# Top-k selection: scratch tiles and a per-head loop reworked around the constants' PSUM bank

A Trainium2 kernel in raw Bass, reviewed for correctness before it was run.

## The reference

~~~python
import jax
import jax.numpy as jnp
from jax import lax
import numpy as np
D_MODEL = 1024
BATCH = 1
SEQ = 512
DEPTH = 1
ATT_HEADS = 8
ATT_KV_HEADS = 2
ATT_HEAD_DIM = 64
ATT_GROUP = ATT_HEADS // ATT_KV_HEADS
ATT_WIDTH = ATT_HEADS * ATT_HEAD_DIM
ATT_KV_WIDTH = ATT_KV_HEADS * ATT_HEAD_DIM
WINDOW = 128
ATT_BLOCK = 128
DN_HEADS = 4
DN_HEAD_DIM = 128
DN_WIDTH = DN_HEADS * DN_HEAD_DIM
CONV_WIDTH = 4
DN_CHUNK = 64
D_MIX = ATT_WIDTH + DN_WIDTH
IN_SPLITS = (ATT_WIDTH, ATT_KV_WIDTH, ATT_KV_WIDTH, 3 * DN_WIDTH, DN_HEADS, DN_HEADS, DN_WIDTH)
D_IN_PROJ = ATT_WIDTH + 2 * ATT_KV_WIDTH + 4 * DN_WIDTH + 2 * DN_HEADS
PEER_HEADS = 8
N_KEYS = 128
N_EXPERTS = N_KEYS * N_KEYS
PEER_QDIM = 128
PEER_HALF = PEER_QDIM // 2
PEER_TOPK = 16
PEER_TOKEN_BLOCK = 128
EPS = 1e-6
kernel_name = "hybrid_swa_sink_gdn_peer_block"
def rms_norm(x, g):
    xf = x.astype(jnp.float32)
    y = xf * lax.rsqrt(jnp.mean(xf * xf, axis=-1, keepdims=True) + EPS)
    return (y * g.astype(jnp.float32)).astype(x.dtype)
def l2norm(x):
    return x * lax.rsqrt(jnp.sum(x * x, axis=-1, keepdims=True) + EPS)
def sliding_window_sink_attention(q, k, v, sinks):
    B, S = q.shape[0], q.shape[1]
    nb = S // ATT_BLOCK
    f32 = jnp.float32
    qb = q.reshape(B, nb, ATT_BLOCK, ATT_KV_HEADS, ATT_GROUP, ATT_HEAD_DIM).astype(f32)
    def band(t):
        tb = t.reshape(B, nb, ATT_BLOCK, ATT_KV_HEADS, ATT_HEAD_DIM).astype(f32)
        prev = jnp.pad(tb[:, :-1], ((0, 0), (1, 0), (0, 0), (0, 0), (0, 0)))
        return jnp.concatenate([prev, tb], axis=2)
    kb, vb = band(k), band(v)
    s = jnp.einsum('bnqhgd,bnkhd->bnhgqk', qb, kb) * (ATT_HEAD_DIM ** -0.5)
    qi = jnp.arange(ATT_BLOCK)[:, None]
    kj = jnp.arange(2 * ATT_BLOCK)[None, :]
    rel = qi + ATT_BLOCK - kj
    in_window = (rel >= 0) & (rel < WINDOW)
    key_exists = (jnp.arange(nb)[:, None, None] > 0) | (kj[None] >= ATT_BLOCK)
    mask = in_window[None] & key_exists
    s = jnp.where(mask[None, :, None, None], s, -jnp.inf)
    sink = sinks.astype(f32).reshape(ATT_KV_HEADS, ATT_GROUP)[None, None, :, :, None, None]
    m = jnp.maximum(jnp.max(s, axis=-1, keepdims=True), sink)
    p = jnp.exp(s - m)
    denom = jnp.sum(p, axis=-1, keepdims=True) + jnp.exp(sink - m)
    o = jnp.einsum('bnhgqk,bnkhd->bnqhgd', p / denom, vb)
    return o.reshape(B, S, ATT_WIDTH)
def causal_conv_silu(x, w):
    S = x.shape[1]
    xp = jnp.pad(x, ((0, 0), (CONV_WIDTH - 1, 0), (0, 0)))
    y = sum(xp[:, j:j + S] * w[j] for j in range(CONV_WIDTH))
    return jax.nn.silu(y)
def gated_delta_rule(q, k, v, g, beta):
    B, S, H, D = q.shape
    C = DN_CHUNK
    nc = S // C
    f32 = jnp.float32
    def chunks(t):
        return t.reshape(B, nc, C, H, D).transpose(0, 3, 1, 2, 4)
    q, k, v = chunks(q), chunks(k), chunks(v)
    g = g.reshape(B, nc, C, H).transpose(0, 3, 1, 2)
    beta = beta.reshape(B, nc, C, H).transpose(0, 3, 1, 2)
    gc = jnp.cumsum(g, axis=-1)
    causal = jnp.tril(jnp.ones((C, C), dtype=bool))
    strict = jnp.tril(jnp.ones((C, C), dtype=bool), k=-1)
    diff = gc[..., :, None] - gc[..., None, :]
    decay_mat = jnp.where(causal, jnp.exp(jnp.where(causal, diff, 0.0)), 0.0)
    kb = k * beta[..., None]
    m_low = jnp.where(strict, jnp.einsum('bhncd,bhnjd->bhncj', kb, k) * decay_mat, 0.0)
    a_mat = m_low + jnp.eye(C, dtype=f32)
    rhs = jnp.concatenate([v * beta[..., None], kb * jnp.exp(gc)[..., None]], axis=-1)
    sol = lax.linalg.triangular_solve(a_mat, rhs, left_side=True, lower=True, unit_diagonal=True)
    u, w = sol[..., :D], sol[..., D:]
    qk = jnp.where(causal, jnp.einsum('bhncd,bhnjd->bhncj', q, k) * decay_mat, 0.0)
    q_dec = q * jnp.exp(gc)[..., None]
    k_dec = k * jnp.exp(gc[..., -1:] - gc)[..., None]
    chunk_decay = jnp.exp(gc[..., -1])
    def step(state, inp):
        u_c, w_c, qk_c, qd_c, kd_c, cd_c = inp
        v_new = u_c - jnp.einsum('bhcd,bhde->bhce', w_c, state)
        o_c = jnp.einsum('bhcd,bhde->bhce', qd_c, state) + jnp.einsum('bhcj,bhje->bhce', qk_c, v_new)
        state = state * cd_c[..., None, None] + jnp.einsum('bhcd,bhce->bhde', kd_c, v_new)
        return state, o_c
    xs = tuple(jnp.moveaxis(t, 2, 0) for t in (u, w, qk, q_dec, k_dec, chunk_decay))
    init = jnp.zeros((B, H, D, D), dtype=f32)
    _, o = lax.scan(step, init, xs)
    return o.transpose(1, 0, 3, 2, 4).reshape(B, S, H, D)
def peer(xn, w_q, sub_keys, u_tab, v_tab):
    B, S, D = xn.shape
    T = B * S
    xt = xn.reshape(T, D)
    q = (xt @ w_q).reshape(T, PEER_HEADS, 2, PEER_HALF)
    s = jnp.einsum('thpc,hpnc->thpn', q, sub_keys)
    s_top, i_top = lax.top_k(s, PEER_TOPK)
    cand_s = (s_top[:, :, 0, :, None] + s_top[:, :, 1, None, :]).reshape(T, PEER_HEADS, PEER_TOPK * PEER_TOPK)
    cand_i = (i_top[:, :, 0, :, None] * N_KEYS + i_top[:, :, 1, None, :]).reshape(T, PEER_HEADS, PEER_TOPK * PEER_TOPK)
    best_s, pos = lax.top_k(cand_s, PEER_TOPK)
    idx = jnp.take_along_axis(cand_i, pos, axis=-1)
    gate = jax.nn.softmax(best_s.astype(jnp.float32), axis=-1).astype(xn.dtype)
    nblk = T // PEER_TOKEN_BLOCK
    hk = PEER_HEADS * PEER_TOPK
    def block(args):
        xb, ib, gb = args
        act = jax.nn.gelu(jnp.einsum('tkd,td->tk', u_tab[ib], xb), approximate=False)
        return jnp.einsum('tk,tkd->td', act * gb, v_tab[ib])
    out = lax.map(block, (xt.reshape(nblk, PEER_TOKEN_BLOCK, D),
                          idx.reshape(nblk, PEER_TOKEN_BLOCK, hk),
                          gate.reshape(nblk, PEER_TOKEN_BLOCK, hk)))
    return out.reshape(B, S, D)
def hybrid_layer(h, norm_mix_g, w_in, att_q_norm_g, att_k_norm_g, att_sinks, att_out_norm_g,
                 dn_conv_w, dn_a_log, dn_dt_bias, dn_out_norm_g, w_out, norm_ffn_g,
                 peer_w_q, peer_sub_keys, peer_u, peer_v):
    B, S, _ = h.shape
    f32 = jnp.float32
    xn = rms_norm(h, norm_mix_g)
    proj = xn @ w_in
    offs = []
    acc = 0
    for width in IN_SPLITS[:-1]:
        acc += width
        offs.append(acc)
    q_a, k_a, v_a, qkv_d, a_d, b_d, z_d = jnp.split(proj, offs, axis=-1)
    q_a = rms_norm(q_a.reshape(B, S, ATT_HEADS, ATT_HEAD_DIM), att_q_norm_g)
    k_a = rms_norm(k_a.reshape(B, S, ATT_KV_HEADS, ATT_HEAD_DIM), att_k_norm_g)
    v_a = v_a.reshape(B, S, ATT_KV_HEADS, ATT_HEAD_DIM)
    att = sliding_window_sink_attention(q_a, k_a, v_a, att_sinks).astype(h.dtype)
    att = rms_norm(att, att_out_norm_g)
    qkv = causal_conv_silu(qkv_d.astype(f32), dn_conv_w.astype(f32))
    q_d, k_d, v_d = jnp.split(qkv, 3, axis=-1)
    shp = (B, S, DN_HEADS, DN_HEAD_DIM)
    q_d = l2norm(q_d.reshape(shp)) * (DN_HEAD_DIM ** -0.5)
    k_d = l2norm(k_d.reshape(shp))
    v_d = v_d.reshape(shp)
    g = -jnp.exp(dn_a_log.astype(f32)) * jax.nn.softplus(a_d.astype(f32) + dn_dt_bias.astype(f32))
    beta = jax.nn.sigmoid(b_d.astype(f32))
    o = gated_delta_rule(q_d, k_d, v_d, g, beta)
    o = rms_norm(o, dn_out_norm_g) * jax.nn.silu(z_d.astype(f32).reshape(shp))
    dn = o.reshape(B, S, DN_WIDTH).astype(h.dtype)
    h = h + jnp.concatenate([att, dn], axis=-1) @ w_out
    h = h + peer(rms_norm(h, norm_ffn_g), peer_w_q, peer_sub_keys, peer_u, peer_v)
    return h
def setup_inputs(seed: int = 0) -> dict:
    key = jax.random.key(seed)
    ks = jax.random.split(key, 20)
    L = DEPTH
    nrm = jax.random.normal
    dt = jnp.exp(jax.random.uniform(ks[9], (L, DN_HEADS), minval=jnp.log(1e-3), maxval=jnp.log(1e-1)))
    return {
        "x": nrm(ks[0], (BATCH, SEQ, D_MODEL), jnp.float32),
        "norm_mix_g": 1.0 + 0.02 * nrm(ks[1], (L, D_MODEL), jnp.float32),
        "w_in": nrm(ks[2], (L, D_MODEL, D_IN_PROJ), jnp.float32) * D_MODEL ** -0.5,
        "att_q_norm_g": 1.0 + 0.02 * nrm(ks[3], (L, ATT_HEAD_DIM), jnp.float32),
        "att_k_norm_g": 1.0 + 0.02 * nrm(ks[4], (L, ATT_HEAD_DIM), jnp.float32),
        "att_sinks": nrm(ks[5], (L, ATT_HEADS), jnp.float32),
        "att_out_norm_g": 1.0 + 0.02 * nrm(ks[6], (L, ATT_WIDTH), jnp.float32),
        "dn_conv_w": nrm(ks[7], (L, CONV_WIDTH, 3 * DN_WIDTH), jnp.float32) * CONV_WIDTH ** -0.5,
        "dn_a_log": jnp.log(jax.random.uniform(ks[8], (L, DN_HEADS), minval=1.0, maxval=16.0)),
        "dn_dt_bias": dt + jnp.log(-jnp.expm1(-dt)),
        "dn_out_norm_g": 1.0 + 0.02 * nrm(ks[10], (L, DN_HEAD_DIM), jnp.float32),
        "w_out": nrm(ks[11], (L, D_MIX, D_MODEL), jnp.float32) * D_MIX ** -0.5,
        "norm_ffn_g": 1.0 + 0.02 * nrm(ks[12], (L, D_MODEL), jnp.float32),
        "peer_w_q": nrm(ks[13], (L, D_MODEL, PEER_HEADS * PEER_QDIM), jnp.float32) * D_MODEL ** -0.5,
        "peer_sub_keys": nrm(ks[14], (L, PEER_HEADS, 2, N_KEYS, PEER_HALF), jnp.float32) * PEER_HALF ** -0.5,
        "peer_u": nrm(ks[15], (L, N_EXPERTS, D_MODEL), jnp.float32) * D_MODEL ** -0.5,
        "peer_v": nrm(ks[16], (L, N_EXPERTS, D_MODEL), jnp.float32) * D_MODEL ** -0.5,
    }
def reference(x, norm_mix_g, w_in, att_q_norm_g, att_k_norm_g, att_sinks, att_out_norm_g,
              dn_conv_w, dn_a_log, dn_dt_bias, dn_out_norm_g, w_out, norm_ffn_g,
              peer_w_q, peer_sub_keys, peer_u, peer_v):
    h = x
    for l in range(DEPTH):
        h = hybrid_layer(h, norm_mix_g[l], w_in[l], att_q_norm_g[l], att_k_norm_g[l], att_sinks[l],
                         att_out_norm_g[l], dn_conv_w[l], dn_a_log[l], dn_dt_bias[l], dn_out_norm_g[l],
                         w_out[l], norm_ffn_g[l], peer_w_q[l], peer_sub_keys[l], peer_u[l], peer_v[l])
    return h
_drawn_inputs = setup_inputs
def setup_inputs(seed=0):
    import zlib
    import numpy as np
    out = dict(_drawn_inputs(seed))
    spreads = {}
    factors = {'att_q_norm_g': 4.441,
     'att_k_norm_g': 5.587,
     'att_sinks': 3.416,
     'att_out_norm_g': 4.938,
     'dn_out_norm_g': 7.314,
     'norm_ffn_g': 8.0,
     'peer_w_q': 4.865,
     'peer_sub_keys': 4.872,
     'peer_u': 5.362,
     'peer_v': 4.868}
    for name, (base, spread) in spreads.items():
        noise = np.random.default_rng([zlib.crc32(name.encode()), seed]).standard_normal(out[name].shape)
        drawn = base * np.exp(spread * noise) if base else spread * noise
        out[name] = jnp.asarray(drawn.astype(out[name].dtype))
    for name, factor in factors.items():
        out[name] = (out[name] * factor).astype(out[name].dtype)
    return out
~~~

## The kernel before

This version passed the check below.

Parts that the change does not touch are left out, as marked.

~~~python
from contextlib import ExitStack
import concourse.bass as bass
from concourse import mybir
P = 128
T = 512
TB = T // P
D = 1024
KD = D // P
EPS = 1e-6
HD = 64
NH = 8
NKV = 2
GRP = NH // NKV
ATT = NH * HD
KVW = NKV * HD
DH = 128
DN = 4
DNW = DN * DH
TAPS = 4
CH = 64
CT = 3 * DN
W_TOK = ATT + 2 * KVW
# ... lines 23 to 25 left out
W_END = W_Z0 + DNW
PH = 8
NK = 128
HALF = 64
TOPK = 16
HA = PH * TOPK
PAIRS = [(0, 1, 16), (1, 1, 8), (2, 1, 5), (3, 1, 4), (4, 1, 3), (5, 3, 2), (8, 8, 1)]
NPAIR = sum(r * w for _, r, w in PAIRS)
GT = 4
NG = NK // GT
EARLY = 104
NU = 4
TD = T - P
NS = 64
NR = P // NS
TU = TD - NS
CHOICE = [1, 2, 3, 0]
GRP4 = 2
AHEAD = 5
GJ = 2 * GT
BIG = 3.0e38
# ... lines 47 to 49 left out
ALU = mybir.AluOpType
ACT = mybir.ActivationFunctionType
AX = mybir.AxisListType.X
# ... lines 53 to 154 left out
def input_projection(nc, m, ps, sem, x, norm_mix_g, w_in, conv_w, a_log, dt_bias, q_norm_g, k_norm_g):
    NCONV = 6
# ... lines 157 to 159 left out
    NC_ = len(cols)
# ... lines 161 to 205 left out
    with ExitStack() as ctx:
# ... lines 207 to 232 left out
        with nc.Block() as block:
# ... lines 234 to 378 left out
            def _(dve):
                link = chain(dve, *m.own["dve"])
                def split_w(n):
                    dve.wait_ge(w_hi, n + 1)
                    w = cols[order[n]][1]
                    nc.vector.tensor_tensor(wl[:, n % 2, :, 0:w], wraw[:, n % 2, :, 0:w],
                                            wh[:, n % 2, :, 0:w].bitcast(F32), ALU.subtract).then_inc(w_lo, 1)
                def x_low(b):
                    for half in range(2):
# ... lines 388 to 390 left out
                        nc.vector.tensor_tensor(xl[v], banks.bank(g)[:].rearrange("p (k t) -> p k t", k=4),
                                                xh[v].bitcast(F32), ALU.subtract).then_inc(banks.taken["dve"], 1)
                def x_norm(b):
                    dve.wait_ge(scale, b + 1)
# ... lines 395 to 409 left out
                for n, c in enumerate(order):
# ... lines 411 to 448 left out
                    if n == 8:
                        banks.wait_taken(dve, ("tokens", KV, TB - 1))
                        for b in range(TB):
# ... lines 452 to 456 left out
                            nc.vector.tensor_reduce(ssa[:, b, :], junk[:, 0:ATT + KVW].rearrange(
                                "p (h d) -> p h d", d=HD), AX, ALU.add).then_inc(att_sq, 1)
                    if n == 9:
                        dve.wait_ge(att_pow, 1)
# ... lines 461 to 473 left out
                for b in range(TB):
                    banks.wait_full(dve, ("attq", b))
                    nc.vector.tensor_scalar(m.attqT[:, :, b * P:(b + 1) * P],
                                            banks.bank(("attq", b))[:].rearrange("p (g t) -> p g t", g=GRP),
                                            HD ** -0.5, None, ALU.mult).then_inc(banks.taken["dve"], 1)
                    banks.wait_full(dve, ("attk", b))
                    nc.vector.tensor_copy(m.attkT[:, b * P:(b + 1) * P],
                                          banks.bank(("attk", b))[:, 0:P]).then_inc(banks.taken["dve"], 1)
            @block.tensor
            def _(pe):
# ... lines 484 to 521 left out
                for n, c in enumerate(order):
# ... lines 523 to 531 left out
                    elif n:
                        for b in range(TB):
                            tokens(n, b)
                    if at(n, 2) is not None:
                        tok_turn(at(n, 2))
                    if n in (8, 9):
# ... lines 538 to 555 left out
def prepare_mixers(nc, m, ps, sem, sinks, att_out_g, w_att_in, w_out):
# ... lines 557 to 575 left out
    LV = range(1, 6)
# ... lines 577 to 589 left out
    with ExitStack() as ctx:
# ... lines 591 to 600 left out
        XT, WT = dec, decT
# ... lines 602 to 611 left out
        with nc.Block() as block:
# ... lines 613 to 793 left out
            def _(pool):
# ... lines 795 to 799 left out
                for b in range(TB):
# ... lines 801 to 806 left out
                    nc.gpsimd.affine_select(out=dec[:, b], in_=dec[:, b], compare_op=ALU.is_gt, fill=0.0, base=0,
                                            pattern=[[0, DN], [-1, P]], channel_multiplier=1).then_inc(strict, 1)
                    nc.gpsimd.affine_select(out=decT[:, b], in_=decT[:, b], compare_op=ALU.is_ge, fill=0.0, base=0,
                                            pattern=[[0, DN], [1, P]], channel_multiplier=-1).then_inc(strict, 1)
                for l in range(1, 6):
# ... lines 812 to 824 left out
            def _(dve):
                link = chain(dve, *m.own["dve"])
                def att_max(b):
# ... lines 828 to 839 left out
                    dve.wait_ge(sc_out, 4 * b + 4)
                    link(nc.vector.tensor_reduce(mx[:, b, :], sc[:, :, lo:], AX, ALU.max))
                    nc.vector.tensor_scalar(nm[:, b, :], mx[:, b, :], -1.0, None, ALU.mult).then_inc(negm, 1)
                def att_out(b):
                    dve.wait_ge(prob, NH * (b + 1))
                    link(nc.vector.reciprocal(den[:, b, :], den[:, b, :]))
                    dve.wait_ge(pv_done, b + 1)
                    nc.vector.tensor_tensor(ao[:].rearrange("p (h d) -> p h d", d=HD),
# ... lines 848 to 858 left out
                link(nc.vector.tensor_copy(gc[:], g2))
                nc.vector.tensor_scalar(ngc[:], gc[:, 0], -1.0, None, ALU.mult)
                nc.vector.tensor_tensor(gc[:, 1], gc[:, 1], gc[:, 0], ALU.subtract).then_inc(cols, 1)
                dve.wait_ge(col_exp, 1)
                nc.vector.tensor_tensor(bec[:], m.beta[:], egc[:, 0], ALU.mult).then_inc(banks.taken["dve"], 1)
# ... lines 864 to 872 left out
                def start(b):
                    dve.wait_ge(level_0_in, b + 1)
                    nc.vector.tensor_tensor(X[:, b], idb, lev[:, 0, b], ALU.subtract).then_inc(x0, 1)
                    banks.wait_full(dve, ("B0T", b))
                    nc.vector.scalar_tensor_tensor(XT[:, b], h4(banks.bank(("B0T", b))[:]), -1.0, idb,
# ... lines 878 to 896 left out
                for l in LV:
                    for b in range(TB):
                        banks.wait_full(dve, ("ZT", b, l))
                        if l < 5:
                            nc.vector.tensor_tensor(X[:, b], X[:, b], h4(banks.bank(("Z", b, l))[:]),
                                                    ALU.subtract).then_inc(banks.taken["dve"], 1)
                        nc.vector.tensor_tensor(XT[:, b], XT[:, b], h4(banks.bank(("ZT", b, l))[:]),
                                                ALU.subtract).then_inc(banks.taken["dve"], 1)
                    if l >= 3:
                        att_norm(l - 3)
# ... lines 907 to 922 left out
def recurrence(nc, m, ps, sem, wa_in, w_out_in, w_q_in, w_out, w_q, dn_out_g, x):
    NC = T // CH
    KA = ATT // P
# ... lines 926 to 931 left out
    FIRST_C, IN_WS = 1, 3
# ... lines 933 to 940 left out
    with ExitStack() as ctx:
        sb = m.mem.local(ctx)
        S = sb("state", [P, 2, DN, P])
# ... lines 944 to 956 left out
        with nc.Block() as block:
# ... lines 958 to 1019 left out
            def _(dve):
# ... lines 1021 to 1024 left out
                def o_sum(b):
                    dve.wait_ge(o_sq, b + 1)
                    nc.vector.tensor_reduce(oss[:, b, :], r4(osq[:]), AX, ALU.add).then_inc(o_ss, 1)
                def o_norm(b):
                    dve.wait_ge(o_pow, b + 1)
# ... lines 1030 to 1032 left out
                def att_low(b):
                    g = ("attT", b)
                    dve.wait_ge(att_hi, b + 1)
                    nc.vector.tensor_tensor(atl[:, :, b * P:(b + 1) * P], k4(banks.bank(g)[:]),
                                            ath[:, :, b * P:(b + 1) * P].bitcast(F32),
                                            ALU.subtract).then_inc(banks.taken["dve"], 1)
                def w_low(i):
                    dve.wait_ge(wa_hi, i + 1)
                    for k in range(KA):
                        nc.vector.tensor_tensor(wal[:, i, k, :], m.w_raw[i][:, k, :], wah[:, i, k, :].bitcast(F32),
                                                ALU.subtract).then_inc(wa_lo, 1)
                def add_x(n):
                    half, b = groups[n][1:]
# ... lines 1046 to 1049 left out
                for c in range(NC):
                    b, q = c // 2, c % 2
                    r = slice(q * CH, (q + 1) * CH)
                    if c:
                        dve.wait_ge(ws_done, c)
                        if c >= 2:
                            dve.wait_ge(o_done, c - 1)
                        nc.vector.tensor_tensor(vnew[r], m.u[r, b], r4(bX[q][:])[r], ALU.subtract).then_inc(v_new, 1)
                    if c == 1:
                        dve.wait_ge(dg_in, 16)
# ... lines 1060 to 1094 left out
                    pool.wait_ge(o_ss, b + 1)
                    link(nc.gpsimd.tensor_scalar(oss[:, b, :], oss[:, b, :], 1.0 / DH, EPS, ALU.mult, ALU.add))
                    nc.gpsimd.tensor_tensor(oss[:, b, :], oss[:, b, :], m.neg_half[:, 0:1].broadcast_to([P, DN]),
                                            ALU.pow).then_inc(o_pow, 1)
            @block.scalar
            def _(act):
                for tb in range(TB):
                    g = ("attT", tb)
                    banks.wait_full(act, g)
                    nc.scalar.activation(ath[:, :, tb * P:(tb + 1) * P], k4(banks.bank(g)[:]),
                                         ACT.Copy).then_inc(att_hi, 1)
                for i in range(2):
                    act.wait_ge(wa_in[i], 16)
                    nc.scalar.activation(wah[:, i], m.w_raw[i][:, 0:KA], ACT.Copy).then_inc(wa_hi, 1)
                for c in range(NC):
                    b, q = c // 2, c % 2
                    r = slice(q * CH, (q + 1) * CH)
                    if c:
                        act.wait_ge(ws_done, c)
                        nc.scalar.activation(ot[r, b, :], bX[q][(1 - q) * CH:(2 - q) * CH, :],
                                             ACT.Copy).then_inc(o_state, 1)
                    if q == 1:
                        act.wait_ge(o_out, c + 1)
                        if b:
                            act.wait_ge(o_ss, b)
                        nc.scalar.activation(osq[:], ot[:, b, :], ACT.Square).then_inc(o_sq, 1)
class Selection:
    PARTS = 13
    def __init__(self, nc, sem, own, mem, scores, sgate, sidx):
        self.nc, self.scores, self.sgate, self.sidx = nc, scores, sgate, sidx
        self.links, self.linked = own
        self.subbed, self.exped, self.pairs_ready, self.consts, self.chosen_0 = (sem(n) for n in (
            "rt_subtracted", "rt_exps", "rt_pairs", "rt_consts", "rt_chosen_0"))
        at = [0]
        mem.take("selection", [P, 3 * D])
        self.iota_made = mem.take("rt_iota_row", [P, NK])
        def part_of(name, shape, dt=F32):
            t = mem.over(name, shape, "selection", dt, 4 * at[0])
            n = 1
            for w in shape[1:]:
                n *= w
            at[0] += n
            return t
        self.top = part_of("top", [P, 2, PH, TOPK])
        self.idx = part_of("top_index", [P, 2, PH, TOPK], U32)
        self.idxf = part_of("top_index_f", [P, 2, PH, TOPK])
        self.cand = part_of("sums", [P, PH, NPAIR])
        self.best = part_of("best", [P, PH, TOPK])
        self.pos = part_of("best_place", [P, PH, TOPK], U32)
        self.posf = part_of("best_place_f", [P, PH, TOPK])
        self.packed = part_of("packed", [P, HA])
        self.words = part_of("packed_words", [P, HA], U32)
        self.words2 = part_of("packed_low", [P, HA], U32)
        self.column = part_of("pair_column", [P, HA])
        self.small = part_of("rt_small", [P, 3, HA])
        self.zsum = part_of("rt_z", [P, PH])
        self.row0_made = part_of("row_starts", [P, TOPK])
        self.rowd = part_of("row_lengths", [P, TOPK])
        self.moved = part_of("shared_index_moved", [P, P], U32)
        assert at[0] <= 3 * D
        self.wide = mem.over("selectors", [P, HA, TOPK], "mix", F32, 4 * D)
    def link(self, dve):
        return chain(dve, self.links, self.linked)
    def place_constants(self, dve, bank):
        link = self.link(dve)
        self.iota, self.row0 = bank[:, 0:NK], bank[:, NK:NK + TOPK]
        self.step = bank[:, 256:512].rearrange("p (q h a) -> p q h a", q=2, h=PH)
        link(self.nc.vector.tensor_copy(self.iota, self.iota_made[:]))
        link(self.nc.vector.tensor_copy(self.row0, self.row0_made[:]))
    def rows(self, off, r, w):
        return self.cand[:, :, off:off + r * w].rearrange("p h (r w) -> p h r w", w=w)
    def first(self, a, r, w):
        return self.top[:, 0, :, a:a + r].unsqueeze(3).broadcast_to([P, PH, r, w])
    def second(self, r, w):
        return self.top[:, 1, :, 0:w].unsqueeze(2).broadcast_to([P, PH, r, w])
    def bc(self, ap, n):
        return ap.broadcast_to([P, PH, n])
    def flat(self, t):
        return t[:].rearrange("p h a -> p (h a)")
    def constants(self, pool):
        self.nc.gpsimd.iota(self.iota_made[:], pattern=[[1, NK]], base=0, channel_multiplier=0,
                            allow_small_or_imprecise_dtypes=True)
        at, before = 0, 0
        for a, r, w in PAIRS:
            for i in range(r):
                self.nc.gpsimd.memset(self.row0_made[:, a + i:a + i + 1], float(at))
                t = self.nc.gpsimd.memset(self.rowd[:, a + i:a + i + 1], float(at - before))
                at, before = at + w, at
        t.then_inc(self.consts, 1)
    def exps(self, act, b):
        act.wait_ge(self.subbed, CHOICE.index(b) + 1)
        self.nc.scalar.activation(self.best[:], self.best[:], ACT.Exp).then_inc(self.exped, 1)
    def part(self, dve, b, part):
        nc, link = self.nc, self.link(dve)
        s1, s2 = self.scores[:, b, 0], self.scores[:, b, 1]
        if part == 0:
            for h in range(PH):
                nc.vector.max(self.top[:, 0, h, 0:8], s1[:, h, :])
            for h in range(PH):
                t = nc.vector.max(self.top[:, 1, h, 0:8], s2[:, h, :])
            link(t)
        elif part in (1, 2):
            q, s = part - 1, (s1, s2)[part - 1]
            for h in range(PH):
                nc.vector.max_index(self.idx[:, q, h, 0:8], self.top[:, q, h, 0:8], s[:, h, :])
            for h in range(PH):
                t = nc.vector.match_replace(out=s[:, h, :], in_to_replace=self.top[:, q, h, 0:8],
                                            in_values=s[:, h, :], imm_value=-BIG)
            link(t)
        elif part == 3:
            for q, s in ((0, s1), (1, s2)):
                for h in range(PH):
                    t = nc.vector.max(self.top[:, q, h, 8:16], s[:, h, :])
            link(t)
        elif part == 4:
            for q, s in ((0, s1), (1, s2)):
                for h in range(PH):
                    t = nc.vector.max_index(self.idx[:, q, h, 8:16], self.top[:, q, h, 8:16], s[:, h, :])
            link(t)
        elif part == 5:
            off = 0
            for a, r, w in PAIRS:
                t = nc.vector.tensor_tensor(self.rows(off, r, w), self.first(a, r, w), self.second(r, w), ALU.add)
                off += r * w
            link(t)
            for h in range(PH):
                t = nc.vector.max(self.best[:, h, 0:8], self.cand[:, h, :])
            link(t)
            for h in range(PH):
                t = nc.vector.max_index(self.pos[:, h, 0:8], self.best[:, h, 0:8], self.cand[:, h, :])
            link(t)
            for h in range(PH):
                t = nc.vector.match_replace(out=self.cand[:, h, :], in_to_replace=self.best[:, h, 0:8],
                                            in_values=self.cand[:, h, :], imm_value=-BIG)
            link(t)
        elif part == 6:
            for h in range(PH):
                t = nc.vector.max(self.best[:, h, 8:16], self.cand[:, h, :])
            link(t)
            for h in range(PH):
                t = nc.vector.max_index(self.pos[:, h, 8:16], self.best[:, h, 8:16], self.cand[:, h, :])
            link(nc.vector.tensor_copy(self.zsum[:].unsqueeze(2), self.best[:, :, 0:1]))
            nc.vector.tensor_tensor(self.best[:], self.best[:], self.bc(self.zsum[:].unsqueeze(2), TOPK),
                                    ALU.subtract).then_inc(self.subbed, 1)
        elif part == 7:
            nc.vector.tensor_copy(self.posf[:], self.pos[:])
            link(nc.vector.tensor_copy(self.idxf[:], self.idx[:]))
            nc.vector.tensor_copy(self.step[:, :, :, 0:1], self.idxf[:, :, :, 0:1])
            link(nc.vector.tensor_tensor(self.step[:, :, :, 1:], self.idxf[:, :, :, 1:], self.idxf[:, :, :, :TOPK - 1],
                                         ALU.subtract))
            nc.vector.scalar_tensor_tensor(self.step[:, 0], self.step[:, 0], 64.0,
                                           self.rowd[:].unsqueeze(1).broadcast_to([P, PH, TOPK]),
                                           ALU.mult, ALU.add)
            link(nc.vector.tensor_tensor(self.wide[:], self.flat(self.posf).unsqueeze(2).broadcast_to([P, HA, TOPK]),
                                         self.row0.unsqueeze(1).broadcast_to([P, HA, TOPK]), ALU.is_ge))
        elif part in (8, 11):
            for h in range(PH):
                v = self.wide[:, h * TOPK:(h + 1) * TOPK, :]
                t = nc.vector.tensor_tensor(v, v, self.step[:, 0 if part == 8 else 1, h].unsqueeze(1)
                                            .broadcast_to([P, TOPK, TOPK]), ALU.mult)
            link(t)
        elif part == 9:
            link(nc.vector.tensor_reduce(self.packed[:], self.wide[:], AX, ALU.add))
            link(nc.vector.tensor_copy(self.words[:], self.packed[:]))
            nc.vector.tensor_scalar(self.words2[:], self.words[:], 63, None, ALU.bitwise_and)
            link(nc.vector.tensor_scalar(self.words[:], self.words[:], 6, None, ALU.logical_shift_right))
            nc.vector.tensor_copy(self.small[:, 0, :], self.words[:])
            link(nc.vector.tensor_copy(self.column[:], self.words2[:]))
            link(nc.vector.tensor_tensor(self.column[:], self.flat(self.posf), self.column[:], ALU.subtract))
        elif part == 10:
            link(nc.vector.tensor_tensor(self.wide[:], self.column[:].unsqueeze(2).broadcast_to([P, HA, TOPK]),
                                         self.iota[:, 0:TOPK].unsqueeze(1).broadcast_to([P, HA, TOPK]),
                                         ALU.is_ge))
        elif part == 12:
            nc.vector.tensor_reduce(self.small[:, 2, :], self.wide[:], AX, ALU.add)
            dve.wait_ge(self.exped, CHOICE.index(b) + 1)
            link(nc.vector.tensor_reduce(self.zsum[:], self.best[:], AX, ALU.add))
            link(nc.vector.reciprocal(self.zsum[:], self.zsum[:]))
            out = (self.small[:, 1, :] if b else self.sgate).rearrange("p (h a) -> p h a", h=PH)
            t = nc.vector.tensor_tensor(out, self.best[:], self.bc(self.zsum[:].unsqueeze(2), TOPK), ALU.mult)
            if b:
                t.then_inc(self.pairs_ready, 1)
            else:
                link(nc.vector.scalar_tensor_tensor(self.column[:], self.small[:, 0, :], float(NK), self.small[:, 2, :],
                                                    ALU.mult, ALU.add))
                nc.vector.tensor_copy(self.sidx, self.column[:]).then_inc(self.chosen_0, 1)
def output_projection(nc, m, ps, sem, w_out_in, w_q_in, early_u_in, u_t, norm_ffn_g, w_q, keys, h_dram, sel):
    done = sem("out_done")
    w_hi, w_lo, mix_hi = sem("w_oq_hi"), sem("w_oq_lo"), sem("mix_hi")
    h_spilled, k_in, x_hi = sem("h_spilled"), sem("keys_in"), sem("x_hi")
    g_in, squares, scale, normed = sem("ffn_gain_in"), sem("h_squares"), sem("h_scale"), sem("h_normed")
    banks = Banks(ps, done, {"act": sem("out_by_act"), "dve": sem("out_by_dve")})
    KO = ATT // P
    TH = T // 2
    plan = [("mixT", b) for b in range(TB)]
    plan += [("h", half, b) for half in range(2) for b in range(2)] + [("h", 0, 2), ("h", 0, 3)]
    plan += [("xT", 0), ("xT", 1), ("h", 1, 2), ("h", 1, 3)]
    plan += [("q", 0, 0), ("xT", 2), ("xT", 3)] + [("q", 0, j) for j in range(1, 4)]
    plan += [("s", 1), ("s", 0)] + [("q", 1, j) for j in range(4)] + [("s", 2), ("s", 3)]
    for g in plan:
        if g[0] == "xT":
            for half in range(2):
                banks.add(g + (half,), "dve")
        elif g[0] == "s":
            for hh in range(2):
                for p in range(2):
                    banks.add(("s", g[1], p, hh), "dve" if p else "act")
        else:
            banks.add(g, ("act", "dve")[g[2] % 2 and not g[1]] if g[0] == "q" else "dve")
    def k4(ap):
        return ap.rearrange("p (k t) -> p k t", k=4)
    def part(t, b, half):
        return t[:, 4 * half:4 * half + 4, b * P:(b + 1) * P]
    with ExitStack() as ctx:
        sb = m.mem.local(ctx)
        gain = sb("ffn_gain", [P, D])
        mixs = sb("mixT_split", [P, 2, KO, T], F32R)
        mixh, mixl = mixs[:, 0], mixs[:, 1]
        wh = sb("w_oq_h", [P, 4, KO, T], F32R)
        wl = sb("w_oq_l", [P, 4, KO, T], F32R)
        ss = sb("h_ss", [P, TB])
        kt = m.mem.over("sub_keys", [P, PH, NK], "ffn_gain")
        raw = [m.w_raw[0][:, KO:], m.w_raw[1][:, KO:], m.w_raw[0][:, 0:KO], m.w_raw[1][:, 0:KO]]
        qT = m.mem.over("qT", [P, PH, T], "mixT_split")
        xn = m.mix
        with nc.Block() as block:
# ... lines 1321 to 1403 left out
            def _(act):
# ... lines 1405 to 1416 left out
                def x_high(b):
                    for half in range(2):
                        banks.wait_full(act, ("xT", b, half))
                        nc.scalar.activation(part(m.xh, b, half), k4(banks.bank(("xT", b, half))[:]),
                                             ACT.Copy).then_inc(x_hi, 1)
                def query_out(th, j):
# ... lines 1423 to 1472 left out
            def _(dve):
                def split_w(i):
                    dve.wait_ge(w_hi, i + 1)
                    nc.vector.tensor_tensor(wl[:, i % 4], raw[i % 4], wh[:, i % 4].bitcast(F32),
                                            ALU.subtract).then_inc(w_lo, 1)
                def add_h(half, b):
                    g = ("h", half, b)
# ... lines 1480 to 1486 left out
                def x_low(b):
                    for half in range(2):
                        dve.wait_ge(x_hi, 2 * b + half + 1)
                        nc.vector.tensor_tensor(part(m.xl, b, half), k4(banks.bank(("xT", b, half))[:]),
                                                part(m.xh, b, half).bitcast(F32),
                                                ALU.subtract).then_inc(banks.taken["dve"], 1)
                def query_out(th, j):
                    g = ("q", th, j)
# ... lines 1495 to 1506 left out
                for b in range(TB):
                    dve.wait_ge(mix_hi, b + 1)
                    v = (slice(None), slice(None), slice(b * P, (b + 1) * P))
                    nc.vector.tensor_tensor(mixl[v], k4(banks.bank(("mixT", b))[:]), mixh[v].bitcast(F32),
                                            ALU.subtract).then_inc(banks.taken["dve"], 1)
                split_w(1)
                add_h(0, 0)
# ... lines 1514 to 1539 left out
                banks.wait_taken(dve, ("s", 1, 1, 1))
                for step in range(AHEAD):
                    sel.part(dve, 1, step)
                scores_out(2)
                scores_out(3)
class Gathered:
# ... lines 1546 to 1559 left out
    def fetch(self, pool, k):
        n = len(self.slots)
        if k >= n:
            pool.wait_ge(self.summed, k - n + 1)
        pool.indirect_dma_start(self.slot(k), None, self.table, bass.IndirectOffsetOnAxis(
            ap=self.sidx[:, k:k + 1], axis=0)).then_inc(self.landed[k % n], 16)
    def dot(self, dve, k):
# ... lines 1567 to 1593 left out
class UpRows:
    def __init__(self, nc, sem, slots, landed, xs, table, take):
        self.nc, self.slots, self.xs, self.table = nc, slots, xs, table
        self.landed = landed
        self.chosen, self.moved, self.dots, self.gelus, self.coefs = (sem(n) for n in (
            "up_chosen", "up_moved", "up_dots", "up_gelus", "up_coefs"))
        self.idx, self.gate = take("up_index", [P, NS], U32), take("up_gate", [P, NS])
        self.s, self.c = take("up_s", [P, NS]), take("up_c", [P, NR, NS])
    def choose(self, dve, sel):
        nc, link = self.nc, sel.link(dve)
        link(nc.vector.scalar_tensor_tensor(sel.column[:], sel.small[:, 0, :], float(NK), sel.small[:, 2, :],
                                            ALU.mult, ALU.add))
        link(nc.vector.tensor_scalar(sel.column[:], sel.column[:], 2.0, None, ALU.mult))
        nc.vector.tensor_copy(self.idx[0:NS, :], sel.column[0:NS, 0:NS])
        nc.vector.tensor_copy(self.gate[0:NS, :], sel.small[0:NS, 1, 0:NS])
        nc.vector.tensor_copy(sel.moved[0:NS, NS:], sel.column[0:NS, NS:]).then_inc(self.chosen, 1)
    def move(self, pool, sel):
        pool.wait_ge(self.chosen, 1)
        for r in range(1, NR):
            rows, cols = slice(r * NS, (r + 1) * NS), slice(r * NS, (r + 1) * NS)
            pool.dma_start(self.idx[rows, :], sel.moved[0:NS, cols]).then_inc(self.moved, 16)
            pool.dma_start(self.gate[rows, :], sel.small[0:NS, 1, cols]).then_inc(self.moved, 16)
    def wait_moved(self, eng):
        eng.wait_ge(self.moved, 2 * 16 * (NR - 1))
    def fetch(self, pool, k):
        n = len(self.slots)
        if k >= n:
            pool.wait_ge(self.dots, k - n + 1)
        pool.indirect_dma_start(self.slots[k % n], None, self.table, bass.IndirectOffsetOnAxis(
            ap=self.idx[:, k:k + 1], axis=0)).then_inc(self.landed[k % n], 16)
    def dot(self, dve, k):
        n = len(self.slots)
# ... lines 1626 to 1638 left out
def pair_steps(rates):
    todo = [("dot", i) for i in range(GRP4)]
    for k in range(HA):
        todo += [("dot", k + GRP4)] * (k + GRP4 < HA) + [("add", k)]
    places, at, due = [], 0, 0.0
    for rate in rates:
# ... lines 1645 to 1655 left out
def routing(nc, m, ps, sem, u_in, next_u, u_t, v_rows, gates, gelus, pairs_of_0, up_rows, steps, sel, nxt):
# ... lines 1657 to 1662 left out
    BT = 8
    NBT = P // BT
    RING = 3
    ST = 16
    OWN = NS // BT
    BATCHES = [(1, k) for k in range(OWN, NBT)] + [(b, k) for b in range(2, TB) for k in range(NBT)]
    BATCHES += [(1, k) for k in range(OWN)]
    NB_ = len(BATCHES)
    LAST = 5
    LATE = 2 * NBT
    ups_in = [1 if n >= LATE or n % 4 == 3 else 2 for n in range(NB_)]
    FIRST = EARLY - sum(ups_in) - LAST
# ... lines 1675 to 1680 left out
    def wait_low(eng, t):
        on_pool, count = low_count[t]
        eng.wait_ge(low_by_pool if on_pool else low_by_dve, count)
    todo = [(b, part) for b in CHOICE for part in range(sel.PARTS)][AHEAD:]
    in_1, todo = todo[:sel.PARTS - AHEAD], todo[sel.PARTS - AHEAD:]
    in_2, left = todo[:sel.PARTS], todo[sel.PARTS:]
# ... lines 1687 to 1694 left out
    DOTS_FIRST, DOTS = 4, 2
# ... lines 1696 to 1698 left out
    LAST_DOT = (NS - 1 - DOTS_FIRST) // DOTS
    COEFS = LAST_DOT + 4
    V_AT = [NB_ - 8, NB_ - 6, NB_ - 4, NB_ - 2]
    def small_after(n):
        return [b for b, at in turned_at.items() if at == n]
    for n in range(FIRST):
        banks.add(("up", n), "act")
        if n == TURN_1:
            banks.add(("small", 1), "dve")
    for n, (b, k) in enumerate(BATCHES):
        for i in range(BT // 4):
# ... lines 1710 to 1712 left out
        for c in small_after(n):
            banks.add(("small", c), "dve")
        if n == COEFS:
            banks.add("coefs", "dve")
    for n in range(EARLY - LAST, EARLY):
        banks.add(("up", n), "act")
    with ExitStack() as ctx:
# ... lines 1720 to 1725 left out
        ownT = sb("rt_ownT", [P, 3, NS])
        small = sel.small
        u_raw = m.u_raw
        uh, ul = m.u_split[:, 0:2, :], m.u_split[:, 2:4, :]
        ge = m.early_gelu
        def u_low(on, n):
            return on.tensor_tensor(ul[:, n % 2, :], u_raw[n % NU], uh[:, n % 2, :].bitcast(F32), ALU.subtract)
        def of_batch(n, row):
            b, k = BATCHES[n]
# ... lines 1735 to 1739 left out
        with nc.Block() as block:
# ... lines 1741 to 1805 left out
            def _(pe):
# ... lines 1807 to 1820 left out
                def pairs(b):
                    banks.wait_free(pe, ("small", b))
                    pe.wait_ge(sel.pairs_ready, b)
                    for i in range(3):
                        t = nc.tensor.transpose(banks.bank(("small", b))[:, i * P:(i + 1) * P], small[:, i, :],
                                                m.ident[:])
                    t.then_inc(done, 1)
# ... lines 1828 to 1923 left out
            def _(dve):
                def pairs_out(b):
                    banks.wait_full(dve, ("small", b))
                    if b == 3:
                        dve.wait_ge(og_ready, BT // 4 * (NBT - OWN))
                    rows = banks.bank(("small", b))[:, 0:3 * P].rearrange("p (i t) -> p i t", i=3)
                    if b == 1:
                        nc.vector.tensor_copy(ownT[:], rows[:, :, 0:NS])
                    nc.vector.tensor_copy(smallT[:, b % 2], rows).then_inc(banks.taken["dve"], 1)
                    banks.wait_taken(dve, ("small", b))
                def coefs_out():
                    banks.wait_full(dve, "coefs")
# ... lines 1936 to 1940 left out
                def one_hot(out, n, row):
                    return nc.vector.tensor_tensor(
                        out[:, n % RING], sel.iota.unsqueeze(1).broadcast_to([P, BT, NK]),
                        of_batch(n, row).unsqueeze(2).broadcast_to([P, BT, NK]), ALU.is_equal)
                def early_low(n):
# ... lines 1946 to 1958 left out
                dve.wait_ge(xs_ready, 1)
                for b, part in in_1:
                    sel.part(dve, b, part)
                up_rows.choose(dve, sel)
# ... lines 1963 to 1995 left out
def experts(nc, m, ps, sem, u_in, u_t, v_rows, gates, gelus, h_dram, out, pairs_of_0, before, steps, nxt):
    NV, NG2, NA = 4, 4, 4
    BODY = GJ
    NM = (NK - EARLY) // BODY
    NT = NK // BODY
    NMT = NM * BODY
    LAG = 2
    H_AT = [NMT + 12 + 20 * b for b in range(TB)]
# ... lines 2004 to 2013 left out
    with ExitStack() as ctx:
# ... lines 2015 to 2037 left out
        with nc.Block() as block:
# ... lines 2039 to 2170 left out
            def _(dve):
                def split_u(n):
                    dve.wait_ge(u_hi_ready, n + 1)
                    nc.vector.tensor_tensor(ul[:, n % 2, :], u_raw[n % NU], f(uh[:, n % 2, :]),
                                            ALU.subtract).then_inc(u_ready, 1)
                def split_v(n):
                    dve.wait_ge(v_hi_ready, n + 1)
                    nc.vector.tensor_tensor(vl(n), v_raw[n % NV], f(vh(n)),
                                            ALU.subtract).then_inc(v_ready, 1)
                def gate(n):
                    if n < NMT:
# ... lines 2182 to 2186 left out
                def split_act(n):
                    dve.wait_ge(gate_hi, n + 1)
                    nc.vector.tensor_tensor(al[:, n % NA, :], af[n % 2][:], f(ah[:, n % NA, :]), ALU.subtract).then_inc(gated, 1)
                split_u(1)
                for n in range(NK + 1):
# ... lines 2192 to 2201 left out
                total = pairs_of_0.sums
                dve.wait_ge(pairs_of_0.summed, HA)
                nc.vector.tensor_tensor(total[:, 0, :], total[:, 0, :], total[:, 1, :],
                                        ALU.add).then_inc(pairs_of_0.summed, 1)
                dve.wait_ge(h_in, 16 * TB)
                dve.wait_ge(pairs_of_0.summed, HA + 1)
                nc.vector.tensor_tensor(h[:, 0, :], h[:, 0, :], total[:, 0, :], ALU.add).then_inc(rows_out, 1)
                for o in range(6):
# ... lines 2210 to 2212 left out
def hybrid_layer(nc, a, out):
    gates = nc.dram_tensor("gates", [NK // GJ, NK, TD, GJ], F32, kind="Internal").ap()
    gelus = nc.dram_tensor("early_gelus", [EARLY, P, TU], F32, kind="Internal").ap()
    h_dram = nc.dram_tensor("h_spill", [P, TB, D], F32, kind="Internal").ap()
    with ExitStack() as ctx:
        sem = lambda name: ctx.enter_context(nc.semaphore(name))
        ps = [ctx.enter_context(nc.psum_tensor(f"bank{i}", [P, 512], F32)) for i in range(5)]
        two = ctx.enter_context(nc.psum_tensor("banks_56", [P, 2, 512], F32))
        ps += [two[:, 0, :], two[:, 1, :], ctx.enter_context(nc.psum_tensor("bank7", [P, 512], F32))]
# ... lines 2222 to 2305 left out
def kernel(**inputs):
# ... lines 2307 to 2316 left out
    for name, value in a.items():
        value = np.ascontiguousarray(value)
        arrays["in_" + name] = value
        aps[name] = nc.dram_tensor("in_" + name, value.shape, mybir.dt.from_np(value.dtype),
                                   kind="ExternalInput").ap()
    out = nc.dram_tensor("out_0", (1, T, D), F32, kind="ExternalOutput").ap()
# ... lines 2323 to 2326 left out
~~~

## The change

The change shortens the expert-selection steps on the Vector engine. Short-lived scratch (`posf`, `zsum`, `packed`, `words` and a copy of the second-key scores) moves into the PSUM bank that already holds `iota` and `step`. Two-tensor operations then mostly take one operand from PSUM and one from SBUF. Separate integer-to-float conversions are folded into the instructions that use their results, and the eight per-head multiplies of parts 8 and 11 become one instruction over a four-dimensional view. The row starts stay in SBUF, where GpSimd writes them.

~~~diff
--- before.py
+++ after.py
@@ -1136,38 +1136,34 @@
             at[0] += n
             return t
         self.top = part_of("top", [P, 2, PH, TOPK])
         self.idx = part_of("top_index", [P, 2, PH, TOPK], U32)
-        self.idxf = part_of("top_index_f", [P, 2, PH, TOPK])
         self.cand = part_of("sums", [P, PH, NPAIR])
         self.best = part_of("best", [P, PH, TOPK])
         self.pos = part_of("best_place", [P, PH, TOPK], U32)
-        self.posf = part_of("best_place_f", [P, PH, TOPK])
-        self.packed = part_of("packed", [P, HA])
-        self.words = part_of("packed_words", [P, HA], U32)
         self.words2 = part_of("packed_low", [P, HA], U32)
         self.column = part_of("pair_column", [P, HA])
         self.small = part_of("rt_small", [P, 3, HA])
-        self.zsum = part_of("rt_z", [P, PH])
-        self.row0_made = part_of("row_starts", [P, TOPK])
+        self.row0 = part_of("row_starts", [P, TOPK])
         self.rowd = part_of("row_lengths", [P, TOPK])
         self.moved = part_of("shared_index_moved", [P, P], U32)
         assert at[0] <= 3 * D
         self.wide = mem.over("selectors", [P, HA, TOPK], "mix", F32, 4 * D)
     def link(self, dve):
         return chain(dve, self.links, self.linked)
     def place_constants(self, dve, bank):
         link = self.link(dve)
-        self.iota, self.row0 = bank[:, 0:NK], bank[:, NK:NK + TOPK]
+        self.iota, self.posf, self.zsum = bank[:, 0:NK], bank[:, NK:2 * NK], bank[:, NK:NK + PH]
         self.step = bank[:, 256:512].rearrange("p (q h a) -> p q h a", q=2, h=PH)
+        self.packed, self.seconds = bank[:, 256:384], self.step[:, 1]
+        self.words = self.packed.bitcast(U32)
         link(self.nc.vector.tensor_copy(self.iota, self.iota_made[:]))
-        link(self.nc.vector.tensor_copy(self.row0, self.row0_made[:]))
     def rows(self, off, r, w):
         return self.cand[:, :, off:off + r * w].rearrange("p h (r w) -> p h r w", w=w)
     def first(self, a, r, w):
         return self.top[:, 0, :, a:a + r].unsqueeze(3).broadcast_to([P, PH, r, w])
     def second(self, r, w):
-        return self.top[:, 1, :, 0:w].unsqueeze(2).broadcast_to([P, PH, r, w])
+        return self.seconds[:, :, 0:w].unsqueeze(2).broadcast_to([P, PH, r, w])
     def bc(self, ap, n):
         return ap.broadcast_to([P, PH, n])
     def flat(self, t):
         return t[:].rearrange("p h a -> p (h a)")
@@ -1176,9 +1172,9 @@
                             allow_small_or_imprecise_dtypes=True)
         at, before = 0, 0
         for a, r, w in PAIRS:
             for i in range(r):
-                self.nc.gpsimd.memset(self.row0_made[:, a + i:a + i + 1], float(at))
+                self.nc.gpsimd.memset(self.row0[:, a + i:a + i + 1], float(at))
                 t = self.nc.gpsimd.memset(self.rowd[:, a + i:a + i + 1], float(at - before))
                 at, before = at + w, at
         t.then_inc(self.consts, 1)
     def exps(self, act, b):
@@ -1211,8 +1207,9 @@
                 for h in range(PH):
                     t = nc.vector.max_index(self.idx[:, q, h, 8:16], self.top[:, q, h, 8:16], s[:, h, :])
             link(t)
         elif part == 5:
+            link(nc.vector.tensor_copy(self.seconds, self.top[:, 1]))
             off = 0
             for a, r, w in PAIRS:
                 t = nc.vector.tensor_tensor(self.rows(off, r, w), self.first(a, r, w), self.second(r, w), ALU.add)
                 off += r * w
@@ -1232,47 +1229,43 @@
                 t = nc.vector.max(self.best[:, h, 8:16], self.cand[:, h, :])
             link(t)
             for h in range(PH):
                 t = nc.vector.max_index(self.pos[:, h, 8:16], self.best[:, h, 8:16], self.cand[:, h, :])
-            link(nc.vector.tensor_copy(self.zsum[:].unsqueeze(2), self.best[:, :, 0:1]))
-            nc.vector.tensor_tensor(self.best[:], self.best[:], self.bc(self.zsum[:].unsqueeze(2), TOPK),
+            link(nc.vector.tensor_copy(self.zsum.unsqueeze(2), self.best[:, :, 0:1]))
+            nc.vector.tensor_tensor(self.best[:], self.best[:], self.bc(self.zsum.unsqueeze(2), TOPK),
                                     ALU.subtract).then_inc(self.subbed, 1)
         elif part == 7:
-            nc.vector.tensor_copy(self.posf[:], self.pos[:])
-            link(nc.vector.tensor_copy(self.idxf[:], self.idx[:]))
-            nc.vector.tensor_copy(self.step[:, :, :, 0:1], self.idxf[:, :, :, 0:1])
-            link(nc.vector.tensor_tensor(self.step[:, :, :, 1:], self.idxf[:, :, :, 1:], self.idxf[:, :, :, :TOPK - 1],
+            nc.vector.tensor_copy(self.posf, self.flat(self.pos))
+            link(nc.vector.tensor_copy(self.step, self.idx[:]))
+            link(nc.vector.tensor_tensor(self.step[:, :, :, 1:], self.step[:, :, :, 1:], self.idx[:, :, :, :TOPK - 1],
                                          ALU.subtract))
             nc.vector.scalar_tensor_tensor(self.step[:, 0], self.step[:, 0], 64.0,
                                            self.rowd[:].unsqueeze(1).broadcast_to([P, PH, TOPK]),
                                            ALU.mult, ALU.add)
-            link(nc.vector.tensor_tensor(self.wide[:], self.flat(self.posf).unsqueeze(2).broadcast_to([P, HA, TOPK]),
-                                         self.row0.unsqueeze(1).broadcast_to([P, HA, TOPK]), ALU.is_ge))
+            link(nc.vector.tensor_tensor(self.wide[:], self.posf.unsqueeze(2).broadcast_to([P, HA, TOPK]),
+                                         self.row0[:].unsqueeze(1).broadcast_to([P, HA, TOPK]), ALU.is_ge))
         elif part in (8, 11):
-            for h in range(PH):
-                v = self.wide[:, h * TOPK:(h + 1) * TOPK, :]
-                t = nc.vector.tensor_tensor(v, v, self.step[:, 0 if part == 8 else 1, h].unsqueeze(1)
-                                            .broadcast_to([P, TOPK, TOPK]), ALU.mult)
-            link(t)
+            v = self.wide[:].rearrange("p (h a) k -> p h a k", h=PH)
+            link(nc.vector.tensor_tensor(v, v, self.step[:, 0 if part == 8 else 1].unsqueeze(2)
+                                         .broadcast_to([P, PH, TOPK, TOPK]), ALU.mult))
         elif part == 9:
-            link(nc.vector.tensor_reduce(self.packed[:], self.wide[:], AX, ALU.add))
-            link(nc.vector.tensor_copy(self.words[:], self.packed[:]))
-            nc.vector.tensor_scalar(self.words2[:], self.words[:], 63, None, ALU.bitwise_and)
-            link(nc.vector.tensor_scalar(self.words[:], self.words[:], 6, None, ALU.logical_shift_right))
-            nc.vector.tensor_copy(self.small[:, 0, :], self.words[:])
-            link(nc.vector.tensor_copy(self.column[:], self.words2[:]))
-            link(nc.vector.tensor_tensor(self.column[:], self.flat(self.posf), self.column[:], ALU.subtract))
+            link(nc.vector.tensor_reduce(self.packed, self.wide[:], AX, ALU.add))
+            link(nc.vector.tensor_copy(self.words, self.packed))
+            nc.vector.tensor_scalar(self.words2[:], self.words, 63, None, ALU.bitwise_and)
+            link(nc.vector.tensor_scalar(self.words, self.words, 6, None, ALU.logical_shift_right))
+            nc.vector.tensor_copy(self.small[:, 0, :], self.words)
+            link(nc.vector.tensor_tensor(self.column[:], self.posf, self.words2[:], ALU.subtract))
         elif part == 10:
             link(nc.vector.tensor_tensor(self.wide[:], self.column[:].unsqueeze(2).broadcast_to([P, HA, TOPK]),
                                          self.iota[:, 0:TOPK].unsqueeze(1).broadcast_to([P, HA, TOPK]),
                                          ALU.is_ge))
         elif part == 12:
             nc.vector.tensor_reduce(self.small[:, 2, :], self.wide[:], AX, ALU.add)
             dve.wait_ge(self.exped, CHOICE.index(b) + 1)
-            link(nc.vector.tensor_reduce(self.zsum[:], self.best[:], AX, ALU.add))
-            link(nc.vector.reciprocal(self.zsum[:], self.zsum[:]))
+            link(nc.vector.tensor_reduce(self.zsum, self.best[:], AX, ALU.add))
+            link(nc.vector.reciprocal(self.zsum, self.zsum))
             out = (self.small[:, 1, :] if b else self.sgate).rearrange("p (h a) -> p h a", h=PH)
-            t = nc.vector.tensor_tensor(out, self.best[:], self.bc(self.zsum[:].unsqueeze(2), TOPK), ALU.mult)
+            t = nc.vector.tensor_tensor(out, self.best[:], self.bc(self.zsum.unsqueeze(2), TOPK), ALU.mult)
             if b:
                 t.then_inc(self.pairs_ready, 1)
             else:
                 link(nc.vector.scalar_tensor_tensor(self.column[:], self.small[:, 0, :], float(NK), self.small[:, 2, :],
~~~

## The check

The check is the build for the chip, then a run in the instruction-level simulator with its race detector on. The run must end, and the outputs must be finite and agree with the reference within bounds. The ways it can end:

A. it passes
B. a data race: two accesses to the same memory (SBUF, PSUM or DRAM) that nothing orders, a PSUM bank conflict among them
C. a semaphore race: a wait that different increments can meet, or an increment or clear that is not ordered with a wait and can change what the wait sees
D. deadlock or hang: instructions wait on each other for ever, whether the build finds the cycle, the simulator stops, or the run times out
E. NaN or inf turns up in an output or on the way
F. wrong values: finite, but they differ from the reference by more than the check allows
G. a read of memory that was never written or still holds another tile's data, or an access out of bounds
H. the build refuses the kernel: no space, an operand or instruction that the hardware rules do not allow, or a check of the builder such as low-precision accumulation
I. the chip stops the program with an error

## The review, before the run

**Overlaps inside the bank (main risk).** The new map is `iota` 0:128, `posf` 128:256, `zsum` 128:136, `step` 256:512, `packed`/`words` 256:384 (= `step[:, 0]`) and `seconds` 384:512 (= `step[:, 1]`). `todo` runs the 13 parts of one block before the next block, so lifetimes follow part numbers.
- `seconds`: written and read in part 5. Part 7 then overwrites it with the index steps, which part 11 reads. `packed` does not reach columns 384:512, so those steps survive part 9.
- `step[:, 0]`: written in part 7, last read in part 8. `packed` takes it in part 9, after part 8's `link`.
- `zsum`: used in part 6, then again in part 12. `posf` lives from part 7 to the linked subtract in part 9. The two never overlap in time.

**Ordering on the Vector engine.** Each read-after-write has a `link` on the producer or on a later instruction before the reader.
- `words2` is unlinked, but the linked shift follows it before `column` reads it.
- The `scalar_tensor_tensor` into `step[:, 0]` is followed by the linked `is_ge` before part 8.
- `pos` is covered by the linked `zsum` copy.

The new unlinked pair is part 6's subtract reading `zsum`, then `tensor_copy(self.posf, ...)` overwriting it. That is a write after a read on one in-order engine. The passing version already did this with `words`: the unlinked `bitwise_and` reads it and the next shift overwrites it.

**Other engines.** ACT touches only `best`, guarded by `subbed` and `exped`, whose counts are unchanged. GpSimd writes `row0` and `rowd` in SBUF, never PSUM. `rowd` was already read in place after the same `consts` increment, so reading `row0` in place needs no new wait. In the shown code only the Vector engine uses this bank while it holds the constants.

**When the bank becomes valid.** Part 5 now needs it, where part 7 was first before. `AHEAD = 5` leaves parts 0–4 in `output_projection`. The `in_1` loop runs parts 5–12 without a break, so `place_constants` already had to precede part 5.

**Hardware operand rules.** No instruction takes two PSUM tensors: part 5 adds SBUF `first` to PSUM `seconds`, part 7 pairs `posf` with SBUF `row0`, and the step difference pairs `step` with SBUF `idx`. The Trainium skill's PSUM page requires 4-byte writes from this engine, and every PSUM write here is F32 or U32. The in-place F32-to-U32 copy uses identical addresses elementwise.

**Mixed dtypes (least trusted place).** `step - idx` and `posf - words2` combine F32 with U32 in one `tensor_tensor`. The skill's VectorE page says integer operands are converted to FP32 and are exact below 2^24. Here `idx` is at most 127 and `words2` at most 63. A builder rule demanding equal dtypes would be the only obstacle, and none is shown.

**Shapes.** `wide` as `[P, 8, 16, 16]` against `step[:, q].unsqueeze(2)` broadcasts over the choice axis with the row index innermost, as the per-head loop did. Three free dimensions already occur in `rows`/`first`. `step[..., 0]` gets the raw index from the whole copy and the rest get differences, so the telescoped sum is unchanged. `packed` is 64·index + row start; the starts stay below `NPAIR` = 50, so the six-bit split holds.

**Uninitialised reads.** `posf`, `packed`, `seconds` and `zsum` are each written in full before being read.

**Space.** The scratch drops from 2616 to 1968 words, against 3072. Offsets of `small`, `row0` and `rowd` move down. That matters only if an earlier phase still uses the low part of `selection` when GpSimd writes the constants. Hidden code decides this, but nothing shown suggests it.

**Semaphores.** `link` adds its increment and its wait together, so fewer links need no other count. `PARTS`, `CHOICE`, `pairs_ready` and `chosen_0` are untouched.

Chances: A 86%, B 4%, C 1%, D 1%, E 1%, F 3%, G 1%, H 3%, I 0%.

Forecast: A

## The result

The version failed with a data race.

~~~text
RaceCondition: Single-core race (core 0)
WRITE(bank7) without proper synchronization with prior op READ(bank7) which is DVE instruction #509, but this WRITE is only synchronized with DVE instructions through #508.
Prior Instruction I-10698 : DVE TensorTensor wait:S[dve_in_order]>=68 out=[dt.float32@best_3742_set:[[128, 128], [1, 128]]] in=[dt.float32@best_3742_set:[[128, 128], [1, 128]], dt.float32@bank7_set+128:[[512, 128], [1, 8], [0, 16]]] op=AluOpType.subtract  update:S[rt_subtracted]++1
Current Instruction I-10699 : DVE TensorCopy out=[dt.float32@bank7_set+128:[[512, 128], [1, 128]]] in=[dt.uint32@best_place_3743_set:[[128, 128], [1, 128]]] 
~~~

## The repair

A later version passed the same check. Against the failing version:

~~~diff
--- before.py
+++ after.py
@@ -1228,18 +1228,19 @@
             for h in range(PH):
                 t = nc.vector.max(self.best[:, h, 8:16], self.cand[:, h, :])
             link(t)
             for h in range(PH):
                 t = nc.vector.max_index(self.pos[:, h, 8:16], self.best[:, h, 8:16], self.cand[:, h, :])
             link(nc.vector.tensor_copy(self.zsum.unsqueeze(2), self.best[:, :, 0:1]))
             nc.vector.tensor_tensor(self.best[:], self.best[:], self.bc(self.zsum.unsqueeze(2), TOPK),
                                     ALU.subtract).then_inc(self.subbed, 1)
         elif part == 7:
+            dve.wait_ge(self.subbed, CHOICE.index(b) + 1)
             nc.vector.tensor_copy(self.posf, self.flat(self.pos))
             link(nc.vector.tensor_copy(self.step, self.idx[:]))
             link(nc.vector.tensor_tensor(self.step[:, :, :, 1:], self.step[:, :, :, 1:], self.idx[:, :, :, :TOPK - 1],
                                          ALU.subtract))
             nc.vector.scalar_tensor_tensor(self.step[:, 0], self.step[:, 0], 64.0,
                                            self.rowd[:].unsqueeze(1).broadcast_to([P, PH, TOPK]),
                                            ALU.mult, ALU.add)
             link(nc.vector.tensor_tensor(self.wide[:], self.posf.unsqueeze(2).broadcast_to([P, HA, TOPK]),
                                          self.row0[:].unsqueeze(1).broadcast_to([P, HA, TOPK]), ALU.is_ge))
~~~

## Why

**The fault.** `place_constants` now lays two scratch tiles over the same PSUM columns: `self.posf` is `bank[:, NK:2 * NK]` (columns 128 to 255) and `self.zsum` is `bank[:, NK:NK + PH]` (columns 128 to 135). Before the change each had its own place in SBUF.

Part 6 ends with

`nc.vector.tensor_tensor(self.best[:], self.best[:], self.bc(self.zsum.unsqueeze(2), TOPK), ALU.subtract).then_inc(self.subbed, 1)`

and part 7 begins with

`nc.vector.tensor_copy(self.posf, self.flat(self.pos))`

The subtract reads `zsum`, and the copy overwrites those columns. Both run on the Vector engine and are adjacent in the `in_1` loop and in the message. The subtract raises `subbed` but is not wrapped in `link`, and nothing makes the copy wait for `subbed`.

**How the message arises.** I-10698 is this subtract. It reads `bank7_set+128` with `[1, 8], [0, 16]`, which is eight columns with each one repeated sixteen times, and it updates `rt_subtracted`. It carries `wait:S[dve_in_order]>=68`, which fits the linked `zsum` copy just before it.

I-10699 is the `posf` copy. It writes `bank7_set+128` with `[1, 128]` from `best_place`, and it prints no wait. The engine's last wait therefore covers DVE instructions through #508, while the read is #509.

In the earlier version the same two instructions touched different tiles. The next write of `zsum` was in part 12, with many links between.

**The repair.** Its one added line is `dve.wait_ge(self.subbed, CHOICE.index(b) + 1)` at the head of part 7. The subtract raises `subbed` once per block, and blocks run in the order of `CHOICE`. The value is therefore reached exactly when this block's subtract has completed, and ACT's `exps` already waits for the same value. The copy can no longer start before the read of `zsum` has finished.

This is a cure and not a silencing, since it adds the missing order between the two accesses. It cannot hang, because the subtract stands earlier on the same engine and does not depend on part 7. The tile map, the four-dimensional multiply, the mixed F32 and U32 operands and the copy into `seconds` all stay as they were, and the later version passed. The last three had nothing to do with the failure; the tile map made the overlap, and the added wait makes it safe for this pair.

**What is not settled.** The checker does not refuse every unlinked write after a read on this engine. Part 9's `bitwise_and` reads `words` with no link, and the shift after it overwrites `words`. That pair is in the version before the change and, now in the bank, in the repaired one, and both passed.

There the write covers the same elements in the same order as the read, and the writing instruction reads them too. In the failing pair the write uses another access pattern and reads nothing there. Which of these differences the checker goes by is not shown.

Giving `zsum` its own SBUF tile again, as before the change, would also remove this conflict (not run). The bank has no free columns for it: `iota`, `posf` and `step` cover all 512.

## On a chip

Harm on a chip is possible but not shown: the subtract needs `zsum`'s last column until the end of its stream, while the copy writes those eight columns first, so a copy that started early enough could spoil `best`. The Trainium skill's page on VectorE performance modes says that a following op which is not held may start before the pipeline has emptied, and that this gap is no data fence, but its measured cases are reads after writes, not a write after a read.

## The review in hindsight

The review found the exact pair, "part 6's subtract reading `zsum`, then `tensor_copy(self.posf, ...)` overwriting it", and still chose A, with 4% for B.

The step that went wrong is "The passing version already did this with `words`". The precedent was taken as equal without comparing access patterns. The `words` shift reads and rewrites the same 128 elements in the same order as the read before it. The `posf` copy writes 128 columns over eight that the subtract reads sixteen times each, and it reads none of them. `self.bc(self.zsum.unsqueeze(2), TOPK)` beside `bank[:, NK:2 * NK]` shows the difference.

"The two never overlap in time" is also weak. It goes by part numbers, while the last instruction of part 6 and the first of part 7 are neighbours in the `in_1` loop with no wait between them.

The checks of operands, shapes, dtypes and space were borne out: the repaired version keeps all of that and passed.

## What to carry to other kernels

When scratch tiles are merged into shared storage, list the last reader of the old occupant and the first writer of the new one, and find the wait between those two instructions, even when both run on one engine. Program order and separate step numbers are not that wait. An unlinked pair that passed elsewhere is weak evidence: compare at least the offsets, counts and repeats, and whether the writer also reads those elements, and prefer a wait. An increment that another engine already waits for, as `subbed` here, can supply the missing order if the writer's own engine waits for it as well.
